# A change to a kernel

A Trainium2 kernel in Tile for eight cores. Each change is traced through the code before it is run; then its result is given, and at the end why.

## The inputs

From the reference program:

~~~python
D_MODEL = 2048
BATCH = 1
SEQ = 512
DEPTH = 2
N_MIXERS = 2
N_FOX = (DEPTH + 1) // 2
N_RWKV = DEPTH // 2
FOX_HEAD_DIM = 64
FOX_HEADS = D_MODEL // FOX_HEAD_DIM
Q_BLOCK = 128
RWKV_HEAD_DIM = 64
RWKV_HEADS = D_MODEL // RWKV_HEAD_DIM
DECAY_LORA = max(32, int(round(1.8 * math.sqrt(D_MODEL) / 32)) * 32)
ICLR_LORA = max(32, int(round(1.8 * math.sqrt(D_MODEL) / 32)) * 32)
VRES_LORA = max(32, int(round(1.3 * math.sqrt(D_MODEL) / 32)) * 32)
N_SHIFT_MIX = 6
NORM_EPS = 1e-6
LNX_EPS = 64e-5
kernel_name = "fox_rwkv7_interleaved_adaln_trunk"
_drawn_inputs = setup_float32
def setup_float32(seed: int = 0) -> dict:
    key = jax.random.key(0)
    ks = iter(jax.random.split(key, 40))
    D, H = D_MODEL, FOX_HEADS
    def nrm(shape, scale):
        return jax.random.normal(next(ks), shape, jnp.float32) * scale
    def uni(shape, lo, hi):
        return jax.random.uniform(next(ks), shape, jnp.float32, minval=lo, maxval=hi)
    return {
        "x": nrm((BATCH, SEQ, D), 1.0),
        "c": nrm((BATCH, D), 1.0),
        "norm_w": 1.0 + nrm((DEPTH, D), 0.02),
        "w_mod": nrm((DEPTH, D, 3 * D), D ** -0.5),
        "b_mod": nrm((DEPTH, 3 * D), 0.02),
        "fox_w_in": nrm((N_FOX, D, 4 * D + H), D ** -0.5),
        "fox_b_f": uni((N_FOX, H), 1.0, 4.0),
        "fox_q_norm_w": 1.0 + nrm((N_FOX, FOX_HEAD_DIM), 0.02),
        "fox_k_norm_w": 1.0 + nrm((N_FOX, FOX_HEAD_DIM), 0.02),
        "fox_w_out": nrm((N_FOX, D, D), D ** -0.5),
        "rwkv_mu": uni((N_RWKV, N_SHIFT_MIX, D), 0.0, 1.0),
        "rwkv_w_in": nrm((N_RWKV, 4, D, D), D ** -0.5),
        "rwkv_w0": uni((N_RWKV, D), -6.0, -1.0),
        "rwkv_w1": nrm((N_RWKV, D, DECAY_LORA), D ** -0.5),
        "rwkv_w2": nrm((N_RWKV, DECAY_LORA, D), 0.5 * DECAY_LORA ** -0.5),
        "rwkv_a0": nrm((N_RWKV, D), 0.1),
        "rwkv_a1": nrm((N_RWKV, D, ICLR_LORA), D ** -0.5),
        "rwkv_a2": nrm((N_RWKV, ICLR_LORA, D), 0.5 * ICLR_LORA ** -0.5),
        "rwkv_v0": nrm((N_RWKV, D), 0.1),
        "rwkv_v1": nrm((N_RWKV, D, VRES_LORA), D ** -0.5),
        "rwkv_v2": nrm((N_RWKV, VRES_LORA, D), 0.5 * VRES_LORA ** -0.5),
        "rwkv_k_k": 0.85 + nrm((N_RWKV, D), 0.02),
        "rwkv_k_a": 1.0 + nrm((N_RWKV, D), 0.02),
        "rwkv_r_k": nrm((N_RWKV, RWKV_HEADS, RWKV_HEAD_DIM), 0.1),
        "rwkv_lnx_w": 1.0 + nrm((N_RWKV, D), 0.02),
        "rwkv_lnx_b": nrm((N_RWKV, D), 0.02),
        "rwkv_w_out": nrm((N_RWKV, D, D), D ** -0.5),
    }
def setup_float32(seed=0):
    import zlib
    import numpy as np
    out = dict(_drawn_inputs(seed))
    spreads = {}
    factors = {'norm_w': 3.114,
     'fox_q_norm_w': 8.0,
     'fox_k_norm_w': 8.0,
     'rwkv_a0': 3.169,
     'rwkv_v0': 2.924,
     'rwkv_lnx_w': 40.631,
     'rwkv_lnx_b': 39.123,
     'rwkv_k_k': 4.902,
     'rwkv_k_a': 2.676}
    for name, (base, spread) in spreads.items():
        noise = np.random.default_rng([zlib.crc32(name.encode()), seed]).standard_normal(out[name].shape)
        drawn = base * np.exp(spread * noise) if base else spread * noise
        out[name] = __import__('jax').numpy.asarray(drawn.astype(out[name].dtype))
    for name, factor in factors.items():
        out[name] = (out[name] * factor).astype(out[name].dtype)
    return out
def setup_inputs():
    return {k: jnp.asarray(v).astype(jnp.bfloat16) for k, v in setup_float32(0).items()}
~~~

## The kernel

This version passes the check below. Parts that the changes do not touch are left out, as marked.

~~~python
import math
import numpy as np
import ml_dtypes
from concourse import mybir
import concourse.bass as bass
BF = mybir.dt.bfloat16
F32 = mybir.dt.float32
F16 = mybir.dt.float16
ALU = mybir.AluOpType
ACT = mybir.ActivationFunctionType
AX = mybir.AxisListType
RG = [list(range(8))]
C8 = ("core_a", "core_b", "hbm")
LNEXP = "natural_log_exp_and_others"
# ... lines 15 to 58 left out
    return np.concatenate(cols, axis=1).astype(ml_dtypes.bfloat16), off
def kernel(tc, ins, outs):
    nc = tc.nc
    V, A, G, T = nc.vector, nc.scalar, nc.gpsimd, nc.tensor
    tab_np, off = _const_table()
    NT = tab_np.shape[1]
    tab = nc.inline_tensor(tab_np, name="const_tab")
    out = outs[0][0]
    def exchange(dst, src, pattern, kind):
        with tc.collective(replica_groups=RG, shared_outs=[dst], sems=1) as cc:
            (r,) = cc.sems
            inc = cc.remote_dma_broadcast_einops(dst, src, remote_sem=r, **{kind: pattern})
            cc.wait_inc(r, inc, acquire=[dst])
    from contextlib import ExitStack
    with tc.sbuf_pool(name="k", bufs=1) as kp, tc.sbuf_pool(name="w", bufs=1) as wp, \
            tc.sbuf_pool(name="fox", bufs=2) as fx, tc.psum_pool(name="ps", bufs=1) as pp:
        es = ExitStack()
        ea = es.enter_context(tc.sbuf_pool(name="early", bufs=2, reuse_waits="tile"))
        def big(shape, dt=BF):
            return fx.tile(shape, dt, name="bigt", tag="A", bufs=6)
        def ps(X, shape=(128, 512), dt=F32, tag="w"):
# ... lines 80 to 120 stand in the diff
        V.memset(lxe[:], 64e-5)
        lnb = kp.tile([128, 1], F32, name="lnb")
        V.memset(lnb[:], 0.5 * math.log(2.0 ** 20))
        col = kp.tile([128, 76], F32, name="col")
        def cols(src, n, a):
            p = ps("B", (128, n), BF)
            T.transpose(p[:], src[:], idb[0:n, 0:n])
# ... lines 128 to 139 stand in the diff
            for k in range(16):
                T.matmul(pm[:, b:b + 1], lhsT=wm0[k // 8][:, k % 8, b * 128:(b + 1) * 128], rhs=cact[:, k:k + 1], start=(k == 0), stop=(k == 15))
        mod0 = kp.tile([128, 4], F32, name="mod0")
        V.tensor_tensor(out=mod0[:], in0=pm[:], in1=col[:, 32:36], op=ALU.add)
# ... lines 144 to 146 left out
        V.scalar_tensor_tensor(out=g0[:], in0=mall[:, :, 2:4], scalar=1.0, in1=col[:, 16:32].rearrange("p (r b) -> p r b", b=2), op0=ALU.add, op1=ALU.mult)
        V.tensor_copy(out=xs[1][0:1, 0, 0:1], in_=mod0[0:1, 0:1])
        V.tensor_copy(out=xs[1][0:1, 1, 0:1], in_=mod0[0:1, 0:1])
# ... lines 150 to 152 left out
        fw = []
        for j in range(2):
            fw.append(big([128, 16, 256]))
# ... lines 156 to 161 stand in the diff
        ld(out=wf[:], in_=fwv[:, :, bass.ds(pid * 4 + 8192, 4)])
        bft = kp.tile([1, 4], BF, name="bft")
        ld(out=bft[:], in_=ins["fox_b_f"][0:1, :])
# ... lines 165 to 167 left out
        for i, (l, m) in enumerate(((0, 2), (1, 0), (1, 1), (1, 2))):
            ld(out=rr[2 * i:2 * i + 2, :], in_=ch(ins["b_mod"][l][bass.ds(pid * 256 + m * 2048, 256)]))
        ld(out=rr[8:10, :], in_=ch(ins["norm_w"][1][bass.ds(pid * 256, 256)]))
        for i, n in enumerate(("rwkv_w0", "rwkv_a0", "rwkv_v0", "rwkv_k_k", "rwkv_k_a", "rwkv_r_k", "rwkv_lnx_w", "rwkv_lnx_b")):
# ... lines 172 to 178 stand in the diff
            ld(out=d[:], in_=wmv[l][:, :, bass.ds(pid * 256 + m * 2048, 256)])
            wmr.append(d)
        xo = ea.tile([128, 4, 256], BF, name="xo", bufs=1)
        ld(out=xo[:], in_=ins["x"][0].rearrange("(t p) d -> p t d", p=128)[:, :, bass.ds(pid * 256, 256)])
        wout0 = fx.tile([128, 16, 256], BF, name="wout0", bufs=1)
        ld(out=wout0[:], in_=ins["fox_w_out"][0].rearrange("(k p) n -> p k n", p=128))
        l1w = wp.tile([128, 2, 256], BF, name="l1w")
        for n, o, w in (("rwkv_w1", 0, 96), ("rwkv_a1", 96, 96), ("rwkv_v1", 192, 64)):
            ld(out=l1w[:, :, o:o + w], in_=ins[n][0].rearrange("(k p) n -> p k n", p=128))
        l2w = wp.tile([96, 3, 256], BF, name="l2w")
# ... lines 189 to 200 stand in the diff
            A.activation(out=dst, in_=t1[:], func=ACT.Exp, scale=-0.5)
        hT = ea.tile([128, 16, 512], F16, name="hT", bufs=1)
        junk = ea.tile([128, 1024], BF, name="junk", bufs=1)
        junk2 = ea.tile([128, 1024], BF, name="junk2", bufs=1)
        for hf in range(2):
# ... lines 206 to 216 left out
            for k2 in range(8):
                pt = ps("AB"[k2 % 2], (128, 2, 256))
# ... lines 219 to 230 left out
        def proj(X, lhs, rhs, m=128, tag="w"):
            p = ps(X, tag=tag)
            for k in range(16):
                T.matmul(p[0:m, :], lhsT=lhs(k), rhs=rhs(k), start=(k == 0), stop=(k == 15))
            return p
        qk = {}
        for j, nm in ((0, "q"), (1, "k")):
            dst = fx.tile([128, 2, 512], F16, name="qk" + nm, bufs=1)
# ... lines 239 to 241 left out
            for b in range(2):
# ... lines 243 to 245 left out
                pn = ps("B")
                T.matmul(pn[:], lhsT=cb("blk"), rhs=sq[:], start=True, stop=True)
                ln = ea.tile([128, 512], F32, name="ln")
# ... lines 249 to 257 left out
        pb = ps("B", (128, 1))
# ... lines 259 to 264 left out
        V.tensor_copy(out=bf_c[0:68, :], in_=pb[0:68, :])
        fab = ea.tile([68, 512], F32, name="fab", bufs=1)
        fmn = ea.tile([68, 512], F32, name="fmn", bufs=1)
        A.activation(out=fab[:], in_=pf[0:68, :], func=ACT.Abs, bias=bf_c[0:68, :])
        A.activation(out=fab[:], in_=fab[:], func=ACT.Exp, scale=-1.0)
        A.activation(out=fab[:], in_=fab[:], func=ACT.Ln, bias=1.0)
        V.tensor_scalar(out=fmn[:], in0=pf[0:68, :], scalar1=bf_c[0:68, :], scalar2=0.0, op0=ALU.add, op1=ALU.min)
        cum = ea.tile([68, 512], F32, name="cum", bufs=1)
        V.tensor_tensor_scan(out=cum[:], data0=fmn[:], data1=fab[:], initial=0.0, op0=ALU.add, op1=ALU.subtract)
        chi = ea.tile([68, 512], BF, name="chi", bufs=1)
        cmd = ea.tile([68, 512], BF, name="cmd", bufs=1)
        cr = fx.tile([68, 512], BF, name="cr", bufs=1)
        V.tensor_scalar(out=chi[:], in0=cum[:], scalar1=-1.0, scalar2=None, op0=ALU.mult)
        V.scalar_tensor_tensor(out=fmn[:], in0=cum[:], scalar=-1.0, in1=chi[:], op0=ALU.mult, op1=ALU.subtract)
        V.tensor_copy(out=cmd[:], in_=fmn[:])
        V.tensor_copy(out=cr[0:32, :], in_=chi[0:32, :])
        V.tensor_copy(out=cr[32:64, :], in_=cmd[32:64, :])
        V.tensor_tensor(out=cr[64:68, :], in0=fmn[64:68, :], in1=cmd[64:68, :], op=ALU.subtract)
        vT = kp.tile([128, 2, 512], BF, name="vT")
        vtok = fx.tile([128, 4, 256], BF, name="vtok", bufs=1)
        for b in range(2):
            p = proj("A", lambda k: fw[2][:, k, b * 128:(b + 1) * 128], lambda k: hT[:, k, :])
            A.activation(out=vT[:, b, :], in_=p[:], func=ACT.Copy)
            pt = ps("B", (128, 4, 128), BF)
# ... lines 289 to 370 stand in the diff
        HP = [slice(0, 64), slice(64, 128)]
        hlast = kp.tile([128, 2, 2], F16, name="hlast")
        V.memset(hlast[:], 0.0)
        S = kp.tile([128, 2, 64], F32, name="S")
# ... lines 375 to 377 left out
        state = {"Sb": Sb0}
        def f32t():
# ... lines 380 to 402 stand in the diff
            for t in range(2):
                for c in range(2):
                    T.matmul(pss[:, t:t + 1], lhsT=sqx[:, c, t * 128:(t + 1) * 128], rhs=ones[:, 0:1], start=(c == 0), stop=(c == 1))
            st1 = kp.tile([128, 2], F32, name="st1%d" % hf)
            V.tensor_copy(out=st1[:], in_=pss[:])
            sta = kp.tile([128, 8, 2], F32, name="sta%d" % hf)
            exchange(sta[:], st1[:], "R p f -> S p R f", "repeat")
# ... lines 410 to 418 stand in the diff
            for t in range(2):
                T.matmul(pr1[:, t * 128:(t + 1) * 128], lhsT=r1[:, t:t + 1].broadcast_to([128, 128]), rhs=idf[:], start=True, stop=True)
            hq = wk.tile([128, 2, 258], F16, name="hq", bufs=1)
            V.tensor_copy(out=hq[:, :, 0:2], in_=hlast[:])
            for c in range(2):
                V.tensor_tensor(out=gx[:, c, :], in0=gx[:, c, :], in1=pr1[:], op=ALU.mult)
                V.tensor_scalar(out=hq[:, c, 2:258], in0=gx[:, c, :], scalar1=modr[:, 2 + c:3 + c], scalar2=None, op0=ALU.add)
            if hf == 0:
                V.tensor_copy(out=hlast[:], in_=hq[:, :, 256:258])
            xx = wk.tile([128, 2, 256], F16, name="xx", bufs=1)
            V.tensor_tensor(out=xx[:], in0=hq[:, :, 1:257], in1=hq[:, :, 2:258], op=ALU.subtract)
            def mixof(i):
                m = wk.tile([128, 2, 256], F16, name="mix", bufs=3)
                for c in range(2):
                    V.tensor_scalar(out=m[:, c, :], in0=xx[:, c, :], scalar1=col[:, 46 + 2 * i + c:47 + 2 * i + c], scalar2=None, op0=ALU.mult)
                V.tensor_tensor(out=m[:], in0=m[:], in1=hq[:, :, 2:258], op=ALU.add)
                return m
            def gather(i, m):
                g = big([128, 8, 2, 256], F16)
                exchange(g[:], m[:], "R p b t -> S p R b t", "repeat")
                d[i] = g
# ... lines 440 to 451 left out
            lora1(mixof(1), 0, 0, 96)
            lora1(mixof(4), 1, 96, 96)
            mv = mixof(3)
# ... lines 455 to 478 stand in the diff
                return p
            def lora2(idx, w):
                p = ps(X, (128, 2, 256))
                for b in range(2):
                    T.matmul(p[:, b, :], lhsT=l2w[0:w, idx, b * 128:(b + 1) * 128], rhs=d["hall"][0:w, :, idx, :], start=True, stop=True, skip_group_check=True)
                return p
            def blk(rhs):
                p = ps(X, (128, 2, 256))
                T.matmul(p[:].rearrange("p b t -> p (b t)"), lhsT=cb("blk"), rhs=rhs[:].rearrange("p b t -> p (b t)"), start=True, stop=True)
                return p
# ... lines 489 to 510 stand in the diff
            V.tensor_tensor(out=D[:, :, :, 0:64], in0=cs, in1=ref.broadcast_to([128, 2, 4, 64]), op=ALU.subtract)
            V.tensor_tensor(out=D[:, :, :, 64:65], in0=cum_[:, :, 1:257].rearrange("p b (c t) -> p b c t", t=64)[:, :, :, 63:64], in1=ref, op=ALU.subtract)
            A.activation(out=Ep[:], in_=D[:], func=ACT.Exp, scale=c1)
            A.activation(out=En[:], in_=D[:, :, :, 1:65], func=ACT.Exp, scale=-c1)
            fd = wk.tile([128, 2, 5], F32, name="fd", bufs=1)
            V.tensor_tensor(out=fd[:, :, 0:3], in0=cs[:, :, 1:4, 32], in1=cs[:, :, 0:3, 32], op=ALU.subtract)
# ... lines 517 to 523 stand in the diff
            for b in range(2):
                A.activation(out=kkr[:, b, :], in_=pk[:, b, :], func=ACT.Copy, scale=col[:, 64 + b:65 + b])
                A.activation(out=sq[:, b, :], in_=pk[:, b, :], func=ACT.Square, scale=col[:, 64 + b:65 + b])
                V.tensor_scalar(out=kf[:, b, :], in0=tha[:, b, :], scalar1=ka[:, b:b + 1], scalar2=ka[:, 2 + b:3 + b], op0=ALU.mult, op1=ALU.add)
            V.tensor_tensor(out=kpr[:], in0=pk[:], in1=kf[:], op=ALU.mult)
# ... lines 529 to 543 stand in the diff
                return wk.tile([128, 8, 64], dt, name=nm, bufs=bufs)
            def prod(lhs, rhs):
                p = ps(X, (128, 8, 64))
# ... lines 547 to 550 left out
            def fm(t):
                return lambda P, j: t[P, j // 4, (j % 4) * 64:(j % 4) * 64 + 64]
# ... lines 553 to 558 stand in the diff
            p = prod(fm(Am), fm(Bm))
            V.tensor_tensor(out=Lm[:], in0=p[:], in1=mb("ls"), op=ALU.mult)
            Lo = {l: wk.tile([128, 8, 64], BF, name="Lo", bufs=3) for l in (2, 4, 8, 16, 32)}
            V.tensor_tensor(out=Lo[2][:], in0=Lm[:], in1=mb("lv2"), op=ALU.mult)
            V.tensor_tensor(out=X_[:], in0=Lm[:], in1=mb("lv1"), op=ALU.mult)
# ... lines 564 to 569 stand in the diff
                A.activation(out=PT[:], in_=p[:], func=ACT.Copy)
                py_ = prod(cm(X_), cm(PT))
                px_ = prod(cm(PT), cm(X_)) if l < 32 else None
# ... lines 573 to 584 stand in the diff
            V.tensor_tensor(out=ce(BF_[:]), in0=ce(Bm[:]), in1=fb, op=ALU.mult)
            V.tensor_tensor(out=ce(KF_[:]), in0=ce(Km[:]), in1=fb, op=ALU.mult)
            for src, dst in ((BF_, Bk), (KF_, Kk), (vv, Vk)):
                p = prod(fm(src), lambda P, j: idq[P, :])
# ... lines 589 to 595 stand in the diff
                V.scalar_tensor_tensor(out=rk[:, b, :], in0=prr[:, b, :], scalar=col[:, 68 + b:69 + b], in1=kpr[:, b, :], op0=ALU.mult, op1=ALU.mult)
            p = blk(rk)
            V.tensor_tensor(out=bon[:], in0=p[:], in1=vv[:], op=ALU.mult)
            p = prod(fm(Bm), fm(Rm))
# ... lines 600 to 605 stand in the diff
                for b in range(2):
                    V.tensor_scalar(out=Sn[:, b, :], in0=S[:, b, :], scalar1=Ft[:, b, 4:5], scalar2=None, op0=ALU.mult)
                    V.tensor_scalar(out=S[:, b, :], in0=S[:, b, :], scalar1=Ft[:, b, 4:5], scalar2=None, op0=ALU.mult)
                Sb = Sn
            py = ps(X, (128, 2, 256), tag="y")
            for c in range(4):
# ... lines 612 to 631 left out
                    Sn = wk.tile([128, 2, 64], BF, name="Sb")
# ... lines 633 to 636 left out
                for b in range(2):
                    o = slice(c * 64, (c + 1) * 64)
                    for P in HP:
                        T.matmul(py[P, b, o], lhsT=Sb[P, b, :], rhs=Rm[P, b, o], start=True, stop=False, skip_group_check=True)
# ... lines 641 to 654 stand in the diff
            T.matmul(pc[:].rearrange("p b t -> p (b t)"), lhsT=cb("cen"), rhs=yb[:].rearrange("p b t -> p (b t)"), start=True, stop=True)
# ... lines 656 to 658 left out
            ln = f32t()
            A.activation(out=ln[:], in_=pvv[:], func=ACT.Ln, scale=1.0 / 64, bias=lxe[:])
            A.activation(out=ln[:], in_=ln[:], func=ACT.Exp, scale=-0.5)
            yg = t2("yg", bufs=1)
            for b in range(2):
                V.scalar_tensor_tensor(out=ln[:, b, :], in0=pc[:, b, :], scalar=col[:, 70 + b:71 + b], in1=ln[:, b, :], op0=ALU.mult, op1=ALU.mult)
                V.scalar_tensor_tensor(out=ln[:, b, :], in0=ln[:, b, :], scalar=col[:, 72 + b:73 + b], in1=bon[:, b, :], op0=ALU.add, op1=ALU.add)
# ... lines 666 to 675 stand in the diff
                    for b in range(2):
# ... lines 677 to 692 stand in the diff
~~~

## The check

Each version is built for the chip and then run in the instruction-level simulator with its race detector on. The run must end, and the outputs must be finite and agree with the reference within bounds. A version can fail by a data race, a semaphore race, a deadlock, NaN or inf, wrong values, a read of memory that it has not written, or a refusal by the build. The simulator fills memory that was never written with NaN and refuses most reads of bytes that still belong to an earlier tile. Tile gives a tile its slot at its first write; tiles of one tag take their slots in the order in which the code first writes them, while other ready work may be reordered; a deadlock over slots is found when the kernel is built.

## Change 1, to the kernel above

~~~diff
--- before.py
+++ after.py
@@ -80,41 +80,37 @@
             return pp.tile(list(shape), dt, name="pst", tag=tag + X, bufs={"w": 3, "y": 1}[tag])
         pid = nc.sync.partition_id()
         ld = nc.sync.dma_start
-        al = nc.scalar.dma_start
         ch = lambda a: a.rearrange("(k p) -> k p", p=128)
         rc = kp.tile([16, 128], BF, name="rc")
         ld(out=rc[:], in_=ch(ins["c"][0]))
         ctab = kp.tile([128, NT], BF, name="ctab")
         cb = lambda n: ctab[:, off[n][0]:off[n][1]]
-        al(out=ctab[:, 0:128], in_=tab[:, 0:128])
+        ld(out=ctab[:, 0:128], in_=tab[:, 0:128])
         rb = kp.tile([20, 128], BF, name="rb")
-        al(out=rb[0:16, :], in_=ch(ins["norm_w"][0]))
+        nc.scalar.preload_act_table_set(LNEXP)
         wmv = [ins["w_mod"][l].rearrange("(k p) n -> p k n", p=128) for l in range(2)]
         wm0 = [big([128, 8, 512]) for _ in range(2)]
         for half in range(2):
             for j in range(2):
                 ld(out=wm0[half][:, :, j * 256:(j + 1) * 256],
                    in_=wmv[0][:, half * 8:half * 8 + 8, bass.ds(pid * 256 + j * 2048, 256)])
+        for half in range(2):
             ld(out=rb[16 + half * 2:18 + half * 2, :], in_=ch(ins["b_mod"][0][bass.ds(pid * 256 + half * 2048, 256)]))
+        ld(out=rb[0:16, :], in_=ch(ins["norm_w"][0]))
         xs = [big([128, 2, 2048]) for _ in range(2)]
         xsrc = lambda t: ins["x"][0][t * 128:(t + 1) * 128, :]
         for t in range(2):
             ld(out=xs[0][:, t, :], in_=xsrc(t))
-        al(out=ctab[:, 128:NT], in_=tab[:, 128:NT])
         rr = kp.tile([40, 128], BF, name="rr")
-        for i, n in enumerate(("fox_q_norm_w", "fox_k_norm_w")):
-            for r in range(2):
-                al(out=rr[38 + i:39 + i, r * 64:r * 64 + 64], in_=ins[n][0:1, :])
-        al(out=rr[10:22, :], in_=ins["rwkv_mu"][0].rearrange("i (k p) -> (i k) p", p=128))
         idb = cb("id")
         idf = kp.tile([128, 128], F32, name="idf")
         V.tensor_copy(out=idf[:], in_=idb)
         idh = kp.tile([128, 128], F16, name="idh")
-        V.tensor_scalar(out=idh[:], in0=idb, scalar1=0.5, scalar2=None, op0=ALU.mult)
+        V.tensor_scalar(out=idh[:], in0=idb, scalar1=1.0, scalar2=None, op0=ALU.mult)
         ones = kp.tile([128, 128], BF, name="ones")
         G.memset(ones[:], 1.0)
-        onesc = kp.tile([128, 1], F32, name="onesc")
-        G.memset(onesc[:], 1.0)
+        zeroc = kp.tile([128, 1], F32, name="zeroc")
+        G.memset(zeroc[:], 0.0)
         eps_t = kp.tile([128, 1], F32, name="eps_t")
         V.memset(eps_t[:], 1e-6)
         lxe = kp.tile([128, 1], F32, name="lxe")
@@ -128,12 +124,12 @@
             V.tensor_copy(out=col[:, a:a + n], in_=p[:])
         cols(rc, 16, 0)
         th = kp.tile([128, 16], F32, name="thc")
-        A.activation(out=th[:], in_=col[:, 0:16], func=ACT.Tanh, scale=0.5)
         cact = kp.tile([128, 16], F16, name="cact")
-        ch2 = kp.tile([128, 16], F32, name="ch2")
-        V.tensor_scalar(out=ch2[:], in0=col[:, 0:16], scalar1=0.5, scalar2=None, op0=ALU.mult)
-        V.scalar_tensor_tensor(out=cact[:], in0=th[:], scalar=1.0, in1=ch2[:], op0=ALU.add, op1=ALU.mult)
-        nc.scalar.preload_act_table_set(LNEXP)
+        V.tensor_scalar(out=th[:], in0=col[:, 0:16], scalar1=-80.0, scalar2=None, op0=ALU.max)
+        A.activation(out=th[:], in_=th[:], func=ACT.Exp, scale=-1.0)
+        V.tensor_scalar(out=th[:], in0=th[:], scalar1=1.0, scalar2=None, op0=ALU.add)
+        V.reciprocal(out=th[:], in_=th[:])
+        V.tensor_tensor(out=cact[:], in0=th[:], in1=col[:, 0:16], op=ALU.mult)
         cols(rb, 20, 16)
         pm = ps("A", (128, 4))
         for b in range(4):
@@ -156,6 +152,12 @@
             if j == 0:
                 V.tensor_copy(out=fw[0][0:1, 0, 0:1], in_=mod0[0:1, 0:1])
                 V.tensor_copy(out=fw[0][0:1, 8, 0:1], in_=mod0[0:1, 0:1])
+            if j == 1:
+                ld(out=ctab[:, 128:NT], in_=tab[:, 128:NT])
+                for i, n in enumerate(("fox_q_norm_w", "fox_k_norm_w")):
+                    for r in range(2):
+                        ld(out=rr[38 + i:39 + i, r * 64:r * 64 + 64], in_=ins[n][0:1, :])
+                ld(out=rr[10:22, :], in_=ins["rwkv_mu"][0].rearrange("i (k p) -> (i k) p", p=128))
             for half in range(2):
                 ld(out=fw[j][:, half * 8:half * 8 + 8, :], in_=fwv[:, half * 8:half * 8 + 8, bass.ds(pid * 256 + j * 2048, 256)])
         wf = ea.tile([128, 16, 4], BF, name="wf", bufs=1)
@@ -172,7 +174,7 @@
             src = ins[n][0]
             if n == "rwkv_r_k":
                 src = src.rearrange("h n -> (h n)")
-            al(out=rr[22 + 2 * i:24 + 2 * i, :], in_=ch(src))
+            ld(out=rr[22 + 2 * i:24 + 2 * i, :], in_=ch(src))
         wmr = []
         for l, m in ((0, 2), (1, 0), (1, 1), (1, 2)):
             d = big([128, 16, 256])
@@ -189,12 +191,15 @@
         for i, (n, w) in enumerate((("rwkv_w2", 96), ("rwkv_a2", 96), ("rwkv_v2", 64))):
             ld(out=l2w[0:w, i, :], in_=ins[n][0])
         rwv = ins["rwkv_w_in"][0].rearrange("j (k p) n -> j p k n", p=128)
-        rw = {}
-        for j in (1, 2, 0, 3):
-            rw[j] = wp.tile([128, 16, 256], BF, name="rw%d" % j)
-            ld(out=rw[j][:], in_=rwv[j])
+        rw = {j: wp.tile([128, 16, 256], BF, name="rw%d" % j) for j in range(4)}
         wout1 = wp.tile([128, 16, 256], BF, name="wout1")
-        ld(out=wout1[:], in_=ins["rwkv_w_out"][0].rearrange("(k p) n -> p k n", p=128))
+        def late_loads(gate):
+            for j in (1, 2, 0, 3):
+                V.tensor_copy(out=rw[j][0:1, 0, 0:1], in_=gate)
+            V.tensor_copy(out=wout1[0:1, 0, 0:1], in_=gate)
+            for j in (1, 2, 0, 3):
+                ld(out=rw[j][:], in_=rwv[j])
+            ld(out=wout1[:], in_=ins["rwkv_w_out"][0].rearrange("(k p) n -> p k n", p=128))
         def rstd(dst, src, n, nm):
             t1 = kp.tile([128, n], F32, name=nm + "a")
             A.activation(out=t1[:], in_=src, func=ACT.Ln, scale=1.0 / 2048, bias=eps_t[:])
@@ -289,82 +294,148 @@
             for t in range(4):
                 T.transpose(pt[:, t, :], vT[:, b, t * 128:(t + 1) * 128], idb)
             V.tensor_copy(out=vtok[:, :, b * 128:(b + 1) * 128], in_=pt[:])
-        ogs = []
-        oall = []
-        def attention(hf):
-            po = ps("A", (128, 2, 256), tag="y")
-            for i in range(hf * 2, hf * 2 + 2):
-                for h in range(4):
-                    b, hp = h // 2, h % 2
-                    P = slice(hp * 64, hp * 64 + 64)
-                    nk = (i + 1) * 128
-                    s = ps("A")
-                    T.matmul(s[:, 0:nk], lhsT=cb("sel%d" % h)[0:68, :], rhs=cr[:, 0:nk], start=True, stop=False)
-                    T.matmul(s[:, nk - 128:nk], lhsT=idb, rhs=cb("caus"), start=False, stop=False)
-                    T.matmul(s[:, 0:nk], lhsT=qk["q"][P, b, i * 128:(i + 1) * 128], rhs=qk["k"][P, b, 0:nk], start=False, stop=True)
-                    nm = fx.tile([128, 1], F32, name="nm", bufs=4)
-                    V.tensor_reduce(out=nm[:], in_=s[:, 0:nk], axis=AX.X, op=ALU.max, negate=True)
-                    pr = fx.tile([128, 512], F16, name="pr", bufs=3)
-                    rsum = fx.tile([128, 1], F32, name="rsum", bufs=4)
-                    A.activation(out=pr[:, 0:nk], in_=s[:, 0:nk], func=ACT.Exp, bias=nm[:], accum_out=rsum[:])
-                    ri = fx.tile([128, 1], F32, name="ri", bufs=4)
-                    V.reciprocal(out=ri[:], in_=rsum[:])
-                    dgi = fx.tile([128, 128], F16, name="dgi", bufs=2)
-                    V.tensor_scalar(out=dgi[:], in0=idh[:], scalar1=ri[:], scalar2=None, op0=ALU.mult)
-                    pt = ps("A")
-                    for kb in range(i + 1):
-                        T.matmul(pt[:, kb * 128:(kb + 1) * 128], lhsT=pr[:, kb * 128:(kb + 1) * 128], rhs=dgi[:], start=True, stop=True)
-                    pT = fx.tile([128, 512], F16, name="pT", bufs=3)
-                    if h < 3:
-                        A.activation(out=pT[:, 0:nk], in_=pt[:, 0:nk], func=ACT.Copy)
-                    else:
-                        V.tensor_copy(out=pT[:, 0:nk], in_=pt[:, 0:nk])
-                    for kb in range(i + 1):
-                        T.matmul(po[P, b, (i % 2) * 128:(i % 2) * 128 + 128], lhsT=vtok[:, kb, h * 64:(h + 1) * 64], rhs=pT[:, kb * 128:(kb + 1) * 128], start=(kb == 0), stop=(kb == i), skip_group_check=True)
+        ogs, oall, pos = [], [], []
+        zs = fx.tile([128, 2, 512], BF, name="zs", bufs=1)
+        def sigmoid(zc):
+            A.activation(out=zc, in_=zc, func=ACT.Exp, scale=-1.0)
+            A.activation(out=zc, in_=zc, func=ACT.Ln, bias=1.0)
+            A.activation(out=zc, in_=zc, func=ACT.Exp, scale=-1.0)
+        def zfox(hf):
+            p = ps("B", (128, 2, 256), tag="y")
+            for b in range(2):
+                for k in range(16):
+                    T.matmul(p[:, b, :], lhsT=fw[3][:, k, b * 128:(b + 1) * 128], rhs=hT[:, k, hf * 256:(hf + 1) * 256], start=(k == 0), stop=(k == 15), skip_group_check=True)
+                    if k % 4 == 3:
+                        yield
+            tz = ea.tile([128, 2, 256], F32, name="ln")
+            V.tensor_scalar(out=tz[:], in0=p[:], scalar1=-80.0, scalar2=None, op0=ALU.max)
+            sigmoid(tz[:])
+            V.tensor_tensor(out=zs[:, :, hf * 256:(hf + 1) * 256], in0=tz[:], in1=p[:], op=ALU.mult)
+            yield
+        units = [(0, [0, 2]), (0, [1, 3]), (1, [0, 2]), (1, [1, 3])] + [(i, [h]) for i in (2, 3) for h in range(4)]
+        def score(u):
+            i, hs = units[u]
+            n, nk = len(hs), (i + 1) * 128
+            s = ps("A", (128, n, nk))
+            for j, h in enumerate(hs):
+                b, hp = h // 2, h % 2
+                P = slice(hp * 64, hp * 64 + 64)
+                T.matmul(s[:, j, :], lhsT=cb("sel%d" % h)[0:68, :], rhs=cr[:, 0:nk], start=True, stop=False, skip_group_check=True)
+                T.matmul(s[:, j, nk - 128:nk], lhsT=idb, rhs=cb("caus"), start=False, stop=False, skip_group_check=True)
+                T.matmul(s[:, j, :], lhsT=qk["q"][P, b, i * 128:(i + 1) * 128], rhs=qk["k"][P, b, 0:nk], start=False, stop=True, skip_group_check=True)
+            nm = fx.tile([128, n], F32, name="nm", bufs=3)
+            V.tensor_reduce(out=nm[:], in_=s[:], axis=AX.X, op=ALU.max, negate=True)
+            pr = fx.tile([128, n, nk], F16, name="pr", bufs=3)
+            rsum = fx.tile([128, n], F32, name="rsum", bufs=3)
+            for j in range(n):
+                A.activation(out=pr[:, j, :], in_=s[:, j, :], func=ACT.Exp, bias=nm[:, j:j + 1], accum_out=rsum[:, j:j + 1])
+            return pr, rsum
+        def trans(u, pr, rsum):
+            i, hs = units[u]
+            n, nk = len(hs), (i + 1) * 128
+            ri = fx.tile([128, n], F32, name="ri", bufs=3)
+            V.reciprocal(out=ri[:], in_=rsum[:])
+            dgi = fx.tile([128, n, 128], F16, name="dgi", bufs=2)
+            for j in range(n):
+                V.tensor_scalar(out=dgi[:, j, :], in0=idh[:], scalar1=ri[:, j:j + 1], scalar2=None, op0=ALU.mult)
+            pt = ps("A", (128, n, nk))
+            for j in range(n):
+                for kb in range(i + 1):
+                    T.matmul(pt[:, j, kb * 128:(kb + 1) * 128], lhsT=pr[:, j, kb * 128:(kb + 1) * 128], rhs=dgi[:, j, :], start=True, stop=True, skip_group_check=True)
+            pT = fx.tile([128, n, nk], F16, name="pT", bufs=2)
+            if u % 3 != 2:
+                A.activation(out=pT[:], in_=pt[:], func=ACT.Copy)
+            else:
+                V.tensor_copy(out=pT[:], in_=pt[:])
+            return pT
+        def pvmm(u, pT):
+            i, hs = units[u]
+            if i % 2 == 0 and hs[0] == 0:
+                pos.append(ps("A", (128, 2, 256), tag="y"))
+            for j, h in enumerate(hs):
+                b, hp = h // 2, h % 2
+                P = slice(hp * 64, hp * 64 + 64)
+                for kb in range(i + 1):
+                    T.matmul(pos[-1][P, b, (i % 2) * 128:(i % 2) * 128 + 128], lhsT=vtok[:, kb, h * 64:(h + 1) * 64], rhs=pT[:, j, kb * 128:(kb + 1) * 128], start=(kb == 0), stop=(kb == i), skip_group_check=True)
+        def finish_og(hf):
             og = fx.tile([128, 2, 256], BF, name="og", bufs=2)
-            V.tensor_tensor(out=og[:], in0=po[:], in1=zs[:, :, hf * 256:(hf + 1) * 256], op=ALU.mult)
-            ogs.append(og)
-        def gather_og(hf):
+            V.tensor_tensor(out=og[:], in0=pos[-1][:], in1=zs[:, :, hf * 256:(hf + 1) * 256], op=ALU.mult)
             oa = big([128, 8, 2, 256])
-            exchange(oa[:], ogs[hf][:], "R p b t -> S p R b t", "repeat")
+            exchange(oa[:], og[:], "R p b t -> S p R b t", "repeat")
             oall.append(oa)
-        zs = fx.tile([128, 2, 512], BF, name="zs", bufs=1)
-        for b in range(2):
-            p = proj("B", lambda k: fw[3][:, k, b * 128:(b + 1) * 128], lambda k: hT[:, k, :])
-            tz = ea.tile([128, 512], F32, name="tz")
-            A.activation(out=tz[:], in_=p[:], func=ACT.Tanh, scale=0.5)
-            V.scalar_tensor_tensor(out=zs[:, b, :], in0=tz[:], scalar=1.0, in1=p[:], op0=ALU.add, op1=ALU.mult)
-        attention(0)
-        gather_og(0)
-        prm = ps("B", (128, 8), tag="y")
-        for b in range(8):
-            for k in range(16):
-                T.matmul(prm[:, b:b + 1], lhsT=wmr[b // 2][:, k, (b % 2) * 128:(b % 2) * 128 + 128], rhs=cact[:, k:k + 1], start=(k == 0), stop=(k == 15))
+            return og
+        def attention():
+            sc = score(0)
+            tr = None
+            for u in range(len(units)):
+                nx = score(u + 1) if u + 1 < len(units) else None
+                pT = trans(u, *sc)
+                yield
+                if tr is not None:
+                    pvmm(u - 1, tr)
+                if u == 4:
+                    yield "half"
+                tr, sc = pT, nx
+            pvmm(len(units) - 1, tr)
+            yield "half"
+        def run(*gens):
+            gens = list(gens)
+            while gens:
+                for g in list(gens):
+                    try:
+                        next(g)
+                    except StopIteration:
+                        gens.remove(g)
         modr = kp.tile([128, 8], F32, name="modr")
-        V.tensor_tensor(out=modr[:], in0=prm[:], in1=col[:, 36:44], op=ALU.add)
         g1 = kp.tile([128, 2], F32, name="g1")
-        V.scalar_tensor_tensor(out=g1[:], in0=modr[:, 4:6], scalar=1.0, in1=col[:, 44:46], op0=ALU.add, op1=ALU.mult)
-        pg = ps("B", (128, 256))
-        for b in range(2):
-            T.matmul(pg[:, b * 128:(b + 1) * 128], lhsT=modr[:, 6 + b:7 + b].broadcast_to([128, 128]), rhs=idf[:], start=True, stop=True)
         grow = kp.tile([128, 256], F32, name="grow")
-        V.tensor_copy(out=grow[:], in_=pg[:])
         xoT = fx.tile([128, 2, 512], BF, name="xoT", bufs=1)
-        for b in range(2):
-            pt = ps("B", (128, 4, 128), BF)
-            for t in range(4):
-                T.transpose(pt[:, t, :], xo[:, t, b * 128:(b + 1) * 128], idb)
-            V.tensor_copy(out=xoT[:, b, :], in_=pt[:].rearrange("p t c -> p (t c)"))
-        hb = kp.tile([128, 6], F32, name="hb")
-        V.tensor_scalar(out=hb[:], in0=col[:, 58:64], scalar1=0.5, scalar2=None, op0=ALU.mult)
         ka = kp.tile([128, 4], F32, name="ka")
-        V.tensor_scalar(out=ka[:, 0:2], in0=col[:, 66:68], scalar1=0.5, scalar2=None, op0=ALU.mult)
-        V.tensor_scalar(out=ka[:, 2:4], in0=col[:, 66:68], scalar1=-0.5, scalar2=1.0, op0=ALU.mult, op1=ALU.add)
-        attention(1)
-        gather_og(1)
+        def modrest():
+            V.tensor_copy(out=ka[:, 0:2], in_=col[:, 66:68])
+            V.tensor_scalar(out=ka[:, 2:4], in0=col[:, 66:68], scalar1=-1.0, scalar2=1.0, op0=ALU.mult, op1=ALU.add)
+            for b in range(2):
+                pt = ps("B", (128, 4, 128), BF)
+                for t in range(4):
+                    T.transpose(pt[:, t, :], xo[:, t, b * 128:(b + 1) * 128], idb)
+                A.activation(out=xoT[:, b, :], in_=pt[:].rearrange("p t c -> p (t c)"), func=ACT.Copy)
+                yield
+            prm = ps("B", (128, 8))
+            for b in range(8):
+                for k in range(16):
+                    T.matmul(prm[:, b:b + 1], lhsT=wmr[b // 2][:, k, (b % 2) * 128:(b % 2) * 128 + 128], rhs=cact[:, k:k + 1], start=(k == 0), stop=(k == 15))
+                    if k == 15:
+                        yield
+            V.tensor_tensor(out=modr[:], in0=prm[:], in1=col[:, 36:44], op=ALU.add)
+            V.scalar_tensor_tensor(out=g1[:], in0=modr[:, 4:6], scalar=1.0, in1=col[:, 44:46], op0=ALU.add, op1=ALU.mult)
+            yield
+            pg = ps("B", (128, 256))
+            for b in range(2):
+                T.matmul(pg[:, b * 128:(b + 1) * 128], lhsT=modr[:, 6 + b:7 + b].broadcast_to([128, 128]), rhs=idf[:], start=True, stop=True)
+            A.activation(out=grow[:], in_=pg[:], func=ACT.Copy)
+            yield
+        ga = attention()
+        zg = zfox(0)
+        while True:
+            r = next(ga)
+            for _ in range(4):
+                next(zg, None)
+            if r == "half":
+                break
+        run(zg)
+        og0 = finish_og(0)
+        late_loads(og0[0:1, 0, 0:1])
+        fill = [zfox(1), modrest()]
+        for n in range(4):
+            next(ga)
+            for _ in range(5):
+                if fill and next(fill[0], "end") == "end":
+                    fill.pop(0)
+        for g in fill:
+            run(g)
         es.close()
         wk = es.enter_context(tc.sbuf_pool(name="rwk", bufs=2, reuse_waits="tile"))
-        c1 = -0.5 * math.exp(-0.5)
+        c1 = -math.exp(-0.5)
         ce = lambda a: a.rearrange("p b (c t) -> p b c t", t=64)
         mb = lambda n: cb(n).unsqueeze(1).broadcast_to([128, 8, 64])
         idq = cb("idc")
@@ -380,23 +451,19 @@
             return wk.tile([128, 2, 256], F32, name="f32t", bufs=4)
         def b16t():
             return wk.tile([128, 2, 256], BF, name="b16t", bufs=5)
+        mids = {}
         def mid(hf):
             X = "BA"[hf]
-            d = {}
+            d = mids[hf] = {}
             px = ps(X, (128, 2, 256), tag="y")
             for c in range(2):
                 for r in range(8):
                     for b in range(2):
                         T.matmul(px[:, c, :], lhsT=wout0[:, r * 2 + b, c * 128:(c + 1) * 128], rhs=oall[hf][:, r, b, :], start=(r == 0 and b == 0), stop=(r == 7 and b == 1), skip_group_check=True)
+            yield
             x1T = wk.tile([128, 2, 256], F32, name="x1T", bufs=1)
             for c in range(2):
                 V.scalar_tensor_tensor(out=x1T[:, c, :], in0=px[:, c, :], scalar=modr[:, c:c + 1], in1=xoT[:, c, hf * 256:(hf + 1) * 256], op0=ALU.mult, op1=ALU.add)
-            x1k = wk.tile([128, 2, 256], F32, name="x1k", bufs=2)
-            pt = ps(X, (128, 2, 256))
-            for c in range(2):
-                for t in range(2):
-                    T.transpose(pt[:, t, c * 128:(c + 1) * 128], x1T[:, c, t * 128:(t + 1) * 128], idf[:])
-            A.activation(out=x1k[:], in_=pt[:], func=ACT.Copy)
             sqx = b16t()
             A.activation(out=sqx[:], in_=x1T[:], func=ACT.Square)
             pss = ps(X, (128, 2))
@@ -410,9 +477,16 @@
             gx = f32t()
             for c in range(2):
                 A.activation(out=gx[:, c, :], in_=x1T[:, c, :], func=ACT.Copy, scale=g1[:, c:c + 1])
+            x1k = wk.tile([128, 2, 256], F32, name="x1k", bufs=2)
+            pt = ps(X, (128, 2, 256))
+            for c in range(2):
+                for t in range(2):
+                    T.transpose(pt[:, t, c * 128:(c + 1) * 128], x1T[:, c, t * 128:(t + 1) * 128], idf[:])
+            A.activation(out=x1k[:], in_=pt[:], func=ACT.Copy)
+            d["x1k"] = x1k
+            yield
             sts = kp.tile([128, 2], F32, name="sts%d" % hf)
             V.tensor_reduce(out=sts[:], in_=sta[:].rearrange("p r t -> p t r"), axis=AX.X, op=ALU.add)
-            nc.scalar.preload_act_table_set(LNEXP)
             r1 = kp.tile([128, 2], F32, name="r1%d" % hf)
             rstd(r1[:], sts[:], 2, "r1%d" % hf)
             pr1 = ps(X, (128, 256))
@@ -455,24 +529,33 @@
             lora1(mv, 2, 192, 64)
             lrec = wk.tile([96, 8, 3, 32], BF, name="lrec", bufs=1)
             exchange(lrec[:], lpart[:], "R p j (S t) -> S p R j t", "rearrange")
+            yield
             lsum = wk.tile([96, 3, 32], F32, name="lsum", bufs=1)
             V.tensor_reduce(out=lsum[:], in_=lrec[:].rearrange("p r j t -> p j t r"), axis=AX.X, op=ALU.add)
             lhid = wk.tile([96, 3, 32], BF, name="lhid", bufs=1)
-            A.activation(out=lhid[:, 0, :], in_=lsum[:, 0, :], func=ACT.Tanh)
+            lt = kp.tile([96, 32], F32, name="lt%d" % hf)
+            V.tensor_scalar(out=lt[:], in0=lsum[:, 0, :], scalar1=-40.0, scalar2=None, op0=ALU.max)
+            A.activation(out=lt[:], in_=lt[:], func=ACT.Exp, scale=-2.0)
+            V.tensor_scalar(out=lt[:], in0=lt[:], scalar1=1.0, scalar2=None, op0=ALU.add)
+            V.reciprocal(out=lt[:], in_=lt[:])
+            V.tensor_scalar(out=lhid[:, 0, :], in0=lt[:], scalar1=2.0, scalar2=-1.0, op0=ALU.mult, op1=ALU.add)
             V.tensor_copy(out=lhid[:, 1:3, :], in_=lsum[:, 1:3, :])
             hall = wk.tile([96, 8, 3, 32], BF, name="hall", bufs=2)
             exchange(hall[:], lhid[:], "R p j t -> S p R j t", "repeat")
+            d["hall"] = hall
             gather(3, mv)
             gather(0, mixof(0))
-            gather(5, mixof(5))
-            d["hall"], d["x1k"] = hall, x1k
-            return d
-        def rwkv(hf, d):
+            mz = mixof(5)
+            yield
+            gather(5, mz)
+            yield
+        def rwkv(hf):
             X = "BA"[hf]
+            d = mids[hf]
             def t2(nm, dt=BF, bufs=2):
                 return wk.tile([128, 2, 256], dt, name=nm, bufs=bufs)
             def projh(j, i):
-                p = ps(X, (128, 2, 256))
+                p = ps(X, (128, 2, 256), tag="y")
                 for b in range(2):
                     for k in range(16):
                         T.matmul(p[:, b, :], lhsT=rw[j][:, k, b * 128:(b + 1) * 128], rhs=d[i][:, k // 2, k % 2, :], start=(k == 0), stop=(k == 15), skip_group_check=True)
@@ -489,22 +572,24 @@
             Ep = wk.tile([128, 2, 4, 65], BF, name="Ep", bufs=2)
             En = wk.tile([128, 2, 4, 64], BF, name="En", bufs=1)
             Ft = kp.tile([128, 2, 5], F32, name="Ft%d" % hf)
-            tha = t2("tha", bufs=1)
             p = lora2(0, 96)
             tw = f32t()
             for b in range(2):
-                A.activation(out=tw[:, b, :], in_=p[:, b, :], func=ACT.Tanh, scale=0.5, bias=hb[:, b:b + 1])
+                V.tensor_scalar(out=tw[:, b, :], in0=p[:, b, :], scalar1=col[:, 58 + b:59 + b], scalar2=-80.0, op0=ALU.add, op1=ALU.max)
+            sigmoid(tw[:])
             p = lora2(1, 96)
-            for b in range(2):
-                A.activation(out=tha[:, b, :], in_=p[:, b, :], func=ACT.Tanh, scale=0.5, bias=hb[:, 2 + b:3 + b])
-            p = lora2(2, 64)
-            tv = f32t()
-            for b in range(2):
-                A.activation(out=tv[:, b, :], in_=p[:, b, :], func=ACT.Tanh, scale=0.5, bias=hb[:, 4 + b:5 + b])
+            tha = f32t()
+            for b in range(2):
+                V.tensor_scalar(out=tha[:, b, :], in0=p[:, b, :], scalar1=col[:, 60 + b:61 + b], scalar2=-80.0, op0=ALU.add, op1=ALU.max)
+            sigmoid(tha[:])
+            sa = t2("sa", bufs=1)
+            V.tensor_copy(out=sa[:], in_=tha[:])
+            tha = sa
+            yield
             cum_ = wk.tile([128, 2, 258], F32, name="cumS", bufs=1)
             V.memset(cum_[:, :, 0:1], 0.0)
             for b in range(2):
-                V.tensor_tensor_scan(out=cum_[:, b, 1:257], data0=onesc[:].broadcast_to([128, 256]), data1=tw[:, b, :], initial=0.0, op0=ALU.add, op1=ALU.add)
+                V.tensor_tensor_scan(out=cum_[:, b, 1:257], data0=zeroc[:].broadcast_to([128, 256]), data1=tw[:, b, :], initial=0.0, op0=ALU.add, op1=ALU.add)
             D = wk.tile([128, 2, 4, 65], F32, name="D", bufs=1)
             cs = cum_[:, :, 0:256].rearrange("p b (c t) -> p b c t", t=64)
             ref = cs[:, :, :, 32:33]
@@ -517,7 +602,9 @@
             V.tensor_copy(out=fd[:, :, 3:4], in_=D[:, :, 3, 64:65])
             V.tensor_copy(out=fd[:, :, 4:5], in_=cs[:, :, 0, 32:33])
             A.activation(out=Ft[:], in_=fd[:], func=ACT.Exp, scale=c1)
+            yield
             pk = projh(1, 2)
+            yield
             kkr, sq = b16t(), b16t()
             kkn, Am, Bm, Km, kpr = b16t(), t2("Am"), t2("Bm"), t2("Km"), t2("kpr")
             kf = b16t()
@@ -529,15 +616,13 @@
             pn = blk(sq)
             mx = f32t()
             V.tensor_scalar(out=mx[:], in0=pn[:], scalar1=1e-24, scalar2=None, op0=ALU.max)
-            nc.scalar.preload_act_table_set(LNEXP)
             A.activation(out=mx[:], in_=mx[:], func=ACT.Ln, scale=float(2.0 ** 20))
             rs = b16t()
             A.activation(out=rs[:], in_=mx[:], func=ACT.Exp, scale=-0.5, bias=lnb[:])
             V.tensor_tensor(out=kkn[:], in0=kkr[:], in1=rs[:], op=ALU.mult)
             V.tensor_tensor(out=ce(Am[:]), in0=ce(kkn[:]), in1=Ep[:, :, :, 0:64], op=ALU.mult)
             na = b16t()
-            V.tensor_scalar(out=na[:], in0=tha[:], scalar1=-0.5, scalar2=-0.5, op0=ALU.mult, op1=ALU.add)
-            V.tensor_tensor(out=na[:], in0=na[:], in1=kkn[:], op=ALU.mult)
+            V.scalar_tensor_tensor(out=na[:], in0=tha[:], scalar=-1.0, in1=kkn[:], op0=ALU.mult, op1=ALU.mult)
             V.tensor_tensor(out=ce(Bm[:]), in0=ce(na[:]), in1=En[:], op=ALU.mult)
             V.tensor_tensor(out=ce(Km[:]), in0=ce(kpr[:]), in1=En[:], op=ALU.mult)
             def m4(nm, dt=BF, bufs=2):
@@ -553,6 +638,7 @@
             def cm(t):
                 return lambda P, j: t[P, j, :]
             Lm, X_, Y, MT, QB, QK = m4("Lm", bufs=1), m4("X", bufs=1), m4("Y"), m4("MT"), m4("QB"), m4("QK")
+            yield
             p = prod(fm(Bm), fm(Am))
             V.tensor_tensor(out=Y[:], in0=p[:], in1=mb("lvt1"), op=ALU.mult)
             V.tensor_tensor(out=Y[:], in0=Y[:], in1=mb("idc"), op=ALU.add)
@@ -564,6 +650,7 @@
             V.tensor_tensor(out=X_[:], in0=X_[:], in1=mb("idc"), op=ALU.add)
             for l in (4, 8, 16, 32):
                 G.tensor_tensor(out=Lo[l][:], in0=Lm[:], in1=mb("lv%d" % l), op=ALU.mult)
+            yield
             for l in (2, 4, 8, 16, 32):
                 p = prod(cm(Lo[l]), cm(Y))
                 PT = m4("PT", bufs=1)
@@ -573,12 +660,21 @@
                 V.tensor_tensor(out=Y[:], in0=py_[:], in1=Y[:], op=ALU.add)
                 if px_ is not None:
                     V.tensor_tensor(out=X_[:], in0=px_[:], in1=X_[:], op=ALU.add)
+                yield
+            yield "levels"
             pv = projh(2, 3)
+            yield
+            p = lora2(2, 64)
+            tv = f32t()
+            for b in range(2):
+                V.tensor_scalar(out=tv[:, b, :], in0=p[:, b, :], scalar1=col[:, 62 + b:63 + b], scalar2=-80.0, op0=ALU.add, op1=ALU.max)
+            sigmoid(tv[:])
             vv = t2("vv")
             dd = f32t()
             V.tensor_tensor(out=dd[:], in0=vT[:, :, hf * 256:(hf + 1) * 256], in1=pv[:], op=ALU.subtract)
-            V.scalar_tensor_tensor(out=dd[:], in0=tv[:], scalar=1.0, in1=dd[:], op0=ALU.add, op1=ALU.mult)
-            V.scalar_tensor_tensor(out=vv[:], in0=dd[:], scalar=0.5, in1=pv[:], op0=ALU.mult, op1=ALU.add)
+            V.tensor_tensor(out=dd[:], in0=tv[:], in1=dd[:], op=ALU.mult)
+            V.tensor_tensor(out=vv[:], in0=dd[:], in1=pv[:], op=ALU.add)
+            yield
             BF_, KF_ = b16t(), b16t()
             Bk, Kk, Vk = m4("Bk"), m4("Kk"), m4("Vk")
             fb = Ft[:, :, 0:4].unsqueeze(3).broadcast_to([128, 2, 4, 64])
@@ -589,7 +685,9 @@
                 A.activation(out=dst[:], in_=p[:], func=ACT.Copy)
             p = prod(fm(Km), fm(Am))
             V.tensor_tensor(out=MT[:], in0=p[:], in1=mb("us"), op=ALU.mult)
+            yield
             prr = projh(0, 0)
+            yield
             Rm, bon, rk = t2("Rm"), t2("bon"), b16t()
             V.tensor_tensor(out=ce(Rm[:]), in0=ce(prr[:]), in1=Ep[:, :, :, 1:65], op=ALU.mult)
             for b in range(2):
@@ -600,6 +698,15 @@
             V.tensor_tensor(out=QB[:], in0=p[:], in1=mb("ui"), op=ALU.mult)
             p = prod(fm(Km), fm(Rm))
             V.tensor_tensor(out=QK[:], in0=p[:], in1=mb("ui"), op=ALU.mult)
+            yield
+            pz = projh(3, 5)
+            yield
+            zc = f32t()
+            V.tensor_scalar(out=zc[:], in0=pz[:], scalar1=-80.0, scalar2=None, op0=ALU.max)
+            sigmoid(zc[:])
+            zs1 = t2("zs1", bufs=1)
+            V.tensor_tensor(out=zs1[:], in0=zc[:], in1=pz[:], op=ALU.mult)
+            yield "chain"
             Sb = state["Sb"]
             if hf == 1:
                 Sn = wk.tile([128, 2, 64], BF, name="Sb")
@@ -641,14 +748,8 @@
                         T.matmul(py[P, b, o], lhsT=Vk[P, b * 4 + c, :], rhs=QK[P, b * 4 + c, :], start=False, stop=False, skip_group_check=True)
                         T.matmul(py[P, b, o], lhsT=Us[P, b, :], rhs=QB[P, b * 4 + c, :], start=False, stop=True, skip_group_check=True)
                 Sb = Sn
-            pz = projh(3, 5)
-            zc = f32t()
-            V.tensor_scalar(out=zc[:], in0=pz[:], scalar1=-80.0, scalar2=None, op0=ALU.max)
-            A.activation(out=zc[:], in_=zc[:], func=ACT.Exp, scale=-1.0)
-            A.activation(out=zc[:], in_=zc[:], func=ACT.Ln, bias=1.0)
-            A.activation(out=zc[:], in_=zc[:], func=ACT.Exp, scale=-1.0)
-            zs1 = t2("zs1", bufs=1)
-            V.tensor_tensor(out=zs1[:], in0=zc[:], in1=pz[:], op=ALU.mult)
+                yield
+            state["Sb"] = Sb
             yb = b16t()
             A.activation(out=yb[:], in_=py[:], func=ACT.Copy)
             pc = ps(X, (128, 2, 256))
@@ -666,10 +767,7 @@
             V.tensor_tensor(out=yg[:], in0=ln[:], in1=zs1[:], op=ALU.mult)
             ya = big([128, 8, 2, 256])
             exchange(ya[:], yg[:], "R p b t -> S p R b t", "repeat")
-            state["Sb"] = Sb
-            return ya
-        def final(hf, d, ya):
-            X = "BA"[hf]
+            yield "yg"
             for t in range(2):
                 pf2 = ps(X, (128, 256))
                 for r in range(8):
@@ -677,16 +775,47 @@
                         T.matmul(pf2[:], lhsT=ya[:, r, b, t * 128:(t + 1) * 128], rhs=wout1[:, r * 2 + b, :], start=(r == 0 and b == 0), stop=(r == 7 and b == 1))
                 xo2 = wk.tile([128, 256], F32, name="xo2", bufs=1)
                 V.tensor_tensor(out=xo2[:], in0=pf2[:], in1=grow[:], op=ALU.mult)
-                x2 = wk.tile([128, 256], BF, name="x2")
+                x2 = wk.tile([128, 256], BF, name="x2", bufs=1)
                 V.tensor_tensor(out=x2[:], in0=xo2[:], in1=d["x1k"][:, t, :], op=ALU.add)
                 fa = big([128, 8, 256])
                 exchange(fa[:], x2[:], "R p f -> S p R f", "repeat")
                 row = (hf * 2 + t) * 128
                 nc.sync.dma_start(out=out[row:row + 128, :], in_=fa[:].rearrange("p r f -> p (r f)"))
-        d0 = mid(0)
-        d1 = mid(1)
-        ya0 = rwkv(0, d0)
-        ya1 = rwkv(1, d1)
-        final(0, d0, ya0)
-        final(1, d1, ya1)
+        def upto(g, tag):
+            while next(g) != tag:
+                pass
+        def mix(g, tag, h, htag):
+            a = b = False
+            while not (a and b):
+                if not a:
+                    a = next(g) == tag
+                if not b:
+                    b = next(h) == htag
+        m0, m1 = mid(0), mid(1)
+        next(m0)
+        for _ in range(2):
+            next(ga)
+        next(m0)
+        upto(ga, "half")
+        finish_og(1)
+        next(m0)
+        next(m0)
+        next(m1)
+        r0 = rwkv(0)
+        next(r0)
+        next(m1)
+        for _ in range(4):
+            next(r0)
+        next(m1)
+        next(m0)
+        next(r0)
+        next(m1)
+        next(m1)
+        upto(r0, "levels")
+        r1 = rwkv(1)
+        mix(r0, "chain", r1, "levels")
+        mix(r0, "yg", r1, "chain")
+        upto(r1, "yg")
+        run(r0)
+        run(r1)
         es.close()
~~~

### Trace

1. Hunks in order.
- Loads: `al` becomes `ld`; the `ctab[:, 128:NT]` and `rr` loads move into the `fw` loop; `idh` scale 0.5 becomes 1.0; `onesc` becomes `zeroc`.
- `cact` by Exp and reciprocal instead of Tanh.
- `rw` and `wout1` loads wrapped in `late_loads(gate)`.
- Attention as generators: `units`, `score`, `trans`, `pvmm`, `zfox`, `modrest`; tags wA, yA, wB, yB, and nm, pr, pT, dgi.
- `mid` and `rwkv` become generators; `projh` moves to tag y; Tanh gates become `sigmoid`; `final` joins `rwkv`; a driver interleaves m0, m1, r0, r1 and `ga`.

2. Loads. Is a byte read before its moved load? `idb` needs only `ctab[:, 0:128]`, still loaded first. `cols(rb, 20, 16)` follows both `rb` loads. `ctab[:, 128:NT]` is emitted at j == 1, before any printed use of `blk`, `sel` or `caus`. The `fw[0]` gate reads `mod0`, which needs `rb`, `wm0`, `rc` and the identity, all emitted earlier, so the SP queue has no circular wait in the printed lines. Lines 144-146 and 150-152 are left out.

3. `late_loads`: `V.tensor_copy(out=rw[j][0:1, 0, 0:1], in_=gate)` writes first, and the DMA overwrites the whole tile. Tile tracks that write after write. The first reader is `projh(1, 2)` in r0, emitted later. The gate is `og0`, written in `finish_og(0)`, which needs none of these weights.

4. Algebra. Old `zs` was (tanh(p/2)+1)·p = 2·silu, cancelled by 0.5 in `idh`; new `zs` is silu with 1.0. `cact`: c/(1+exp(-c)), same as before. Decay: old scan added 1+tanh = 2·sigmoid with c1 = -0.5e^-0.5; new adds 0+sigmoid with c1 = -e^-0.5. `ka`: sa·k_a + 1 - k_a matches. `na` = -sigmoid·kkn matches. `vv` = pv + sigmoid·(vT - pv) matches. `lt`: 2/(1+exp(-2x)) - 1 is tanh. Clamps at -80 and -40 keep exp at about 5.5e34, finite in fp32. Values agree. Other uses of `idh` or `onesc` would lie in left-out lines.

5. Attention PSUM. `s` is [128, 2, 256] for i = 1: 512 fp32, one bank; i = 3 with n = 1: 512. Does the start of j = 1 destroy j = 0? The Trainium skill's PSUM page says `first_mm` clears bits, not data, and the three j = 0 matmuls are all issued before it, so nothing still accumulates there. The same holds for `pt`, and for `pos`, whose kb loop closes each head before the next. `zfox` finishes b = 0 before b = 1 and `prm` finishes each column. wA holds at most s(u+1), pt(u) and one older tile, within 3.

6. Attention counts. There are 12 units. First loop: yields at u = 0 to 4, then `pvmm(3)`, "half"; `pos[0]` then holds i = 0, 1 for all heads. `zg` gets 24 nexts for 9 yields, with a default. Then four nexts reach u = 8, two reach u = 10, and `upto` runs u = 11, `pvmm(10)`, `pvmm(11)`. A new `pos` is made only at units 0 and 4, the second after `finish_og(0)` reads the first, so yA with one slot suffices. pT has two slots: pT(u-1) and pT(u). pr has three: u and u+1 live. `fill` has 9 + 12 yields and is drained by `run`, so `hT`, `xo` and `ln` are finished before `es.close()`; `ga` afterwards uses only fx, kp, wp and PSUM.

7. Tag A, six slots. wm0 ×2, xs ×2, fw ×2 fill it; the next fw and wmr tiles take released slots. At `oa0`: fw[3] and four wmr are live, so `oa0` is sixth, using a slot freed after the v projection. `oa1` follows `zfox(1)` and `modrest`, which free five.
Later: m0 writes its gathers (2 presumably in lines 440-451, then 3 and 0); r0's `projh(1, 2)` frees 2; m1 adds 2; m0 adds 5; m1 adds 3 and 0: six live. Then m1's `gather(5, mz)` is a seventh. Is that a deadlock? It needs `projh(2, 3)` of r0, later in code. That matmul needs `g3_0`, `rw[2]` and tag yB, and writes no tag A tile; the levels before it use w and wk tags. The next tag A write, `ya`, is later. So other ready work frees the slot and the wait ends.

8. mid/rwkv order. m0 reaches its 4th yield before `next(r0)`, so `hall` and d[3], d[0] exist; its 5th gives d[5] before `projh(3, 5)`. m1 gets exactly five nexts before r1 starts. `oall[1]` is appended by `finish_og(1)` before `next(m1)`. `modr`, `g1` and `xoT` are written in `modrest` before m0. No `next` passes an end.

9. Does `projh` on a single y slot collide? yB: px read in m0 part 2, then pk read in the part after, pv, prr, pz each read before the next `projh`, then py. yA: pos[1], px of m1, then r1's sequence. Each old tile's last reader is emitted before the next first write. wB in `modrest` holds prm over yields, with `pg` after it.

10. Single-slot wk tiles across the interleave. hq and xx of m0 end in part 4, before m1's part 3. En, cumS, D, Lm, X and sa of r0 end by "levels", before r1 begins. zs1: r0's last read is in its 5th step of the second `mix`, r1's write in its 7th. mix (3): mz0 may be live with mv1 and one more. f32t: tw0 overlaps with tha and with gx1, within 4. b16t tiles live inside one segment. Ep, vv, bon and the m4 operands have two slots for two halves.

11. State: `state["Sb"] = Sb` runs in r0 before "yg", and r1 reads it only in `upto(r1, "yg")`, after `mix` has brought r0 to "yg". So `S` and `Sb` go in order.

12. Legality: `tensor_scalar` takes one PSUM input with a column scalar and an immediate; Scalar reads of bf16 PSUM (`xoT`) are allowed at any dtype by the Trainium skill's PSUM page. GpSimd only memsets `zeroc` in SBUF. Space shrinks: `tz` leaves, pT loses a buffer, x2 loses one; dgi and `lt` add little.

13. Weighing. No printed line yields a fault. The riskiest access is the seventh tag A gather of m1, closed by `pv = projh(2, 3)`, which frees `g3_0` without any tag A write before it. Remaining doubt is in left-out uses of `idh` and `onesc`. The forecast is a pass.

Verdict before the run: it passes the check (chance of passing: 82 in 100).

### Result

The version passed the check.

## Why change 1 passed

A near version deadlocked:

~~~text
concourse.bass_interp.DeadlockException: Deadlock detected!
Tile hq_1572 (needed by I-1573, InstTensorCopy from kernel.py::496) is waiting for a slot of tag 'hq' (without tag= or offset=, a tile's tag is its name) of pool 'rwk' (bufs=1); all of that tag's slots are held by hq_1271.
Tile pst_2120 (needed by I-2121, InstMatmult from kernel.py::560) is waiting for a slot of tag 'yB' of pool 'ps' (bufs=1); all of that tag's slots are held by pst_1924.
If the tiles on a line above must be live at the same time, raise bufs= for their tag or give some of them another tag.
[cut]
~~~

From that version to this one:

~~~diff
--- before.py
+++ after.py
@@ -313,5 +313,5 @@
             V.tensor_tensor(out=zs[:, :, hf * 256:(hf + 1) * 256], in0=tz[:], in1=p[:], op=ALU.mult)
             yield
-        units = [(0, [0, 1, 2, 3]), (1, [0, 1]), (1, [2, 3])] + [(i, [h]) for i in (2, 3) for h in range(4)]
+        units = [(0, [0, 2]), (0, [1, 3]), (1, [0, 2]), (1, [1, 3])] + [(i, [h]) for i in (2, 3) for h in range(4)]
         def score(u):
             i, hs = units[u]
@@ -374,5 +374,5 @@
                 if tr is not None:
                     pvmm(u - 1, tr)
-                if u == 3:
+                if u == 4:
                     yield "half"
                 tr, sc = pT, nx
@@ -503,5 +503,5 @@
             V.tensor_tensor(out=xx[:], in0=hq[:, :, 1:257], in1=hq[:, :, 2:258], op=ALU.subtract)
             def mixof(i):
-                m = wk.tile([128, 2, 256], F16, name="mix", bufs=2)
+                m = wk.tile([128, 2, 256], F16, name="mix", bufs=3)
                 for c in range(2):
                     V.tensor_scalar(out=m[:, c, :], in0=xx[:, c, :], scalar1=col[:, 46 + 2 * i + c:47 + 2 * i + c], scalar2=None, op0=ALU.mult)
@@ -546,6 +546,7 @@
             gather(3, mv)
             gather(0, mixof(0))
-            yield
-            gather(5, mixof(5))
+            mz = mixof(5)
+            yield
+            gather(5, mz)
             yield
         def rwkv(hf):
@@ -775,5 +776,5 @@
                 xo2 = wk.tile([128, 256], F32, name="xo2", bufs=1)
                 V.tensor_tensor(out=xo2[:], in0=pf2[:], in1=grow[:], op=ALU.mult)
-                x2 = wk.tile([128, 256], BF, name="x2")
+                x2 = wk.tile([128, 256], BF, name="x2", bufs=1)
                 V.tensor_tensor(out=x2[:], in0=xo2[:], in1=d["x1k"][:, t, :], op=ALU.add)
                 fa = big([128, 8, 256])
~~~

The easiest place to break is `mid(0)` beside `mid(1)`, which share the single `hq` slot. `V.tensor_copy(out=hq[:, :, 0:2], in_=hlast[:])` of m1 runs in its third `next`, before m0's fifth. So with one `hq` slot, a read of the old `hq` in m0's fifth is safe only if it does not wait, through another tag's write order, for work that reads the new `hq`. `mz = mixof(5)` before the `yield` puts m0's last read of `hq` in its fourth; only `gather(5, mz)` comes later, and it reads a `mix` tile.

The near version had `gather(5, mixof(5))` after that `yield`. Its message says the new `hq` tile waits for the one slot, held by an older `hq`. The code makes this a circle: m0's `mixof(5)`, a reader of the old `hq`, writes a `mix` tile that follows m1's `mixof(1)`, `mixof(4)` and `mixof(3)` in code order, and those read the new `hq`. The rule that tiles of one tag are first written in code order comes from the check's statement. The message names the `hq` slot; the `mix` half of the circle is read from the code, so likely.

The `yB` line, a `projh` matmul waiting for its slot, is likely a consequence. `mix` with `bufs=3` leaves room for `mz` to stay live while m1 makes its mixes; whether two slots would do was not run. The deadlock was reported before any result, and this pass settles nothing about the chip.

The trace in hindsight. The forecast was right. Step 10 decided it: "hq and xx of m0 end in part 4, before m1's part 3". It did not say that the `mix` tag's write order would turn a later read into a circle, and step 13 ranked the seventh tag A tile as riskier; that count of six live tiles plus one holds. The recounted figures agree: 9 and 12 yields in `fill`, `pos` made at units 0 and 4, five `next` calls each for m0 and m1, zs1 read at the 5th and written at the 7th. Steps 2, 4 and 7 leaned on left-out lines (load order, other uses of `idh` and `onesc`, the gather of 2); the pass settles those doubts for the simulator.

To carry over. When two generators share a one-slot tag, list the order of their `next` calls and check that the first one's last read of the old tile stands before the second one's first write, including readers that write a tile of another shared tag.
